# A change to a kernel

A Trainium2 kernel in raw Bass. Each change is traced through the code before it is run; then its result is given, and at the end why.

## The inputs

From the reference program:

~~~python
D_MODEL = 1024
BATCH = 1
SEQ = 256
DEPTH = 1
ATTN_HEADS = 8
ATTN_KV_HEADS = 2
ATTN_HEAD_DIM = 128
IDX_HEADS = 4
IDX_HEAD_DIM = 64
TOPK_MAX = 256
Q_BLOCK = 128
ROPE_THETA = 500000.0
ROPE_FRACTION = 4
SSD_EXPAND = 2
SSD_D_INNER = SSD_EXPAND * D_MODEL
SSD_HEAD_DIM = 64
SSD_HEADS = SSD_D_INNER // SSD_HEAD_DIM
SSD_GROUPS = 4
SSD_STATE = 128
SSD_CONV = 4
SSD_CHUNK = 128
SSD_CONV_CH = SSD_D_INNER + 2 * SSD_GROUPS * SSD_STATE
MEM_LEN = 256
MEM_HEADS = 4
MEM_HEAD_DIM = D_MODEL // MEM_HEADS
PEER_HEADS = 8
PEER_N_KEYS = 128
PEER_N_EXPERTS = PEER_N_KEYS * PEER_N_KEYS
PEER_KEY_DIM = 128
PEER_TOPK = 16
PEER_TOKEN_BLOCK = 128
N_BRANCHES = 2
EPS = 1e-6
IN_SPLIT_SIZES = (
    ATTN_HEADS * ATTN_HEAD_DIM,
    ATTN_KV_HEADS * ATTN_HEAD_DIM,
    ATTN_KV_HEADS * ATTN_HEAD_DIM,
    IDX_HEADS * IDX_HEAD_DIM,
    IDX_HEAD_DIM,
    IDX_HEADS,
    SSD_D_INNER,
    SSD_CONV_CH,
    SSD_HEADS,
    N_BRANCHES * D_MODEL,
)
GRID_W = 64
CTX_LEN = 256
def setup_inputs(seed=0):
    out = dict(first_inputs(seed))
    for name, value in second_inputs(seed + 1).items():
        if name != "x":
            out[name + "_2"] = value
    return out
def setup_inputs(seed=0):
    import zlib
    import numpy as np
    out = dict(_drawn_inputs(seed))
    spreads = {}
    factors = {'d_skip': 4.212,
     'ssd_norm_g': 3.249,
     'norm_cross_g': 7.531,
     'norm_mem_g': 6.914,
     'norm_ffn_g': 21.568,
     'norm_final_g': 7.733,
     'ctx_2': 47.303,
     'c_ctx_2': 30.348,
     'hg_norm_2': 11.442,
     'sgu_norm_g_2': 9.429,
     'sgu_norm_b_2': 50.197,
     'b_spatial_2': 10.561,
     'conv_b_2': 35.52,
     'norm_ffn_2': 5.251}
    for name, (base, spread) in spreads.items():
        noise = np.random.default_rng([zlib.crc32(name.encode()), seed]).standard_normal(out[name].shape)
        drawn = base * np.exp(spread * noise) if base else spread * noise
        out[name] = __import__('jax').numpy.asarray(drawn.astype(out[name].dtype))
    for name, factor in factors.items():
        out[name] = (out[name] * factor).astype(out[name].dtype)
    return out
~~~

## The kernel

This version passes the check below. Parts that the changes do not touch are left out, as marked.

~~~python
from contextlib import ExitStack
import numpy as np
import concourse.bass as bass
from concourse import mybir
P = 128
T = 256
TT = T // P
D = 1024
KC = D // P
EPS = 1e-6
TWO_PI = [6.28125, float(np.float32(2 * np.pi - 6.28125) // 2**-20 * 2**-20), 0.0]
TWO_PI[2] = float(2 * np.pi - TWO_PI[0] - TWO_PI[1])
# ... lines 13 to 15 left out
QH, KVH, DH = 8, 2, 128
# ... lines 17 to 20 left out
MH, MD = 4, 256
PH, PK, PTOP = 8, 128, 16
PSLOT = PH * PTOP
# ... lines 24 to 28 left out
U32 = mybir.dt.uint32
F32R = mybir.dt.float32r
I32 = mybir.dt.int32
ALU = mybir.AluOpType
ACT = mybir.ActivationFunctionType
# ... lines 34 to 40 stand in the diff
_n = 0
for _name, _count in SECTIONS:
    FIRST[_name] = _n
    _n += _count
RING = 4
N_RING = _n
EXP0 = FIRST["experts"]
EXPERTS = 2 * P
AFTER = EXP0 + EXPERTS
assert EXP0 % RING == 0 and EXPERTS % RING == 0 and N_RING % RING == 0
FRING = 6
# ... lines 52 to 55 left out
for _name, _w in [("ident", P), ("upto", P), ("ones", P), ("after", P), ("before", P), ("causal", P),
                  ("iota", P), ("freq", 24), ("iota16", 16)]:
# ... lines 58 to 64 left out
for _name, _w in [("g_mix", 8), ("g_cross", 8), ("g_mem", 8), ("g_ffn", 8), ("g_ssd", 16), ("conv_w", 96),
                  ("conv_b", 24), ("c2", 16), ("b_ada", 48), ("g_mix2", 8), ("g_ffn2", 8), ("taps", 198),
# ... lines 67 to 82 left out
class Banks:
    def __init__(self):
        self.fills = [0] * 8
        self.at = {}
        self.next = 0
    def job(self, *name, bank=None):
        b = self.next if bank is None else bank
        self.next = (b + 1) % 8
        self.fills[b] += 1
        self.at[name] = (b, self.fills[b])
    def loop(self, name, turns, width, banks=None):
        for j in range(width):
            self.job(name, j, bank=None if banks is None else banks[j])
        for j in range(width):
            self.fills[self.at[(name, j)][0]] += turns - 1
def plan_banks():
    B = Banks()
    B.start = {}
# ... lines 101 to 176 left out
            B.job("cw", b, t)
    for t in range(TT):
        for h in range(2):
            B.job("a3T", t, h)
    B.loop("pq", 2, 8)
# ... lines 182 to 191 stand in the diff
    for d in range(2):
        for t in range(TT):
            B.job("ce", d, t)
    for d in range(2):
        B.job("cH", d)
# ... lines 197 to 202 stand in the diff
    B.job("h0", bank=4)
    B.loop("h", 31, 4, banks=(5, 6, 7, 4))
    for u in range(3):
        B.job("he", u, bank=5 + u)
    B.next = 4
# ... lines 208 to 239 left out
    for b in range(2):
        for t in range(TT):
            B.job("w2", b, t)
# ... lines 243 to 246 left out
        for h in range(2):
            B.job("f", t, h, bank=2 * t + h)
    B.job("g0", bank=4)
    B.job("a0", bank=6)
    B.loop("ga", (FC - 2) // 2, 4, banks=(5, 7, 4, 6))
# ... lines 252 to 257 stand in the diff
    shape[axis] = n
    return ap.to_broadcast(shape)
class Count:
    def __init__(self, sem):
        self.sem, self.n = sem, 0
    def by(self, ins, n=1):
# ... lines 264 to 271 left out
def build(nc, A):
    B = plan_banks()
    with ExitStack() as ctx:
        where = {}
        def sb(name, shape, dt=F32):
            tensor = ctx.enter_context(nc.sbuf_tensor(name, shape, dt))
            where[name] = nc.sbuf_base - 4 * int(np.prod(shape[1:]))
            return tensor
        def over(name, below, offset, shape):
            return nc.alloc_sbuf_tensor_at(name, shape, F32R, offset=where[below] + 4 * offset)
        def sem(name):
            return ctx.enter_context(nc.semaphore(name))
        ps = ctx.enter_context(nc.psum_tensor("banks", [P, 8, 512], F32))
        bank_full = [sem(f"bank_full{b}") for b in range(8)]
        bank_free = [sem(f"bank_free{b}") for b in range(8)]
        ring = sb("weight_ring", [P, RING, 1024])
        w_hi = sb("weight_high", [P, 2, 1024], F32R)
        w_lo = sb("weight_rest", [P, 2, 1024], F32R)
        arena = sb("arena", [P, 32768])
        scratch = sb("scratch", [P, 2048])
        hres = sb("residual", [P, TT, D])
        actT = sb("act_feature_major", [P, KC, T])
        const = sb("const", [P, N_CONST])
# ... lines 295 to 301 stand in the diff
        gated_lo = over("gated_rest", "scratch", 1024, [P, 2, T])
        x3_hi = over("x3_high", "arena", 22528, [P, KC, T])
        x3_lo = over("x3_rest", "act_feature_major", 0, [P, KC, T])
        hidden_hi = over("hidden_high", "arena", 26624, [P, 2, T])
        hidden_lo = over("hidden_rest", "arena", 27136, [P, 2, T])
        h0 = sb("state_from_context", [P, 2, HH, P])
        mods = sb("modulation", [P, 48, 2])
        modsb = sb("modulation_sums", [P, 64])
        small = sb("small", [P, 1024])
        ring_loaded = [sem(f"ring_loaded{s}") for s in range(RING)]
        ffn_loaded = [sem(f"ffn_loaded{s}") for s in range(FRING)]
        tiles_begun = sem("tiles_begun")
# ... lines 314 to 319 left out
        out_done = sem("out_stored")
        names = """norm_sq norm_ms norm_root xn_ready act_ready rope_ready xbc_ready attn_masked attn_exp
            attn_prob dt_abs dt_l adt_ready acs_ready acs_exp seg_exp m_ready adtb_ready xdtd_ready y_ready
            mem_v merged_ready cl_ready cprob gate_sc gate_exp idx_ready onehot_ready p_ready silu_c
# ... lines 324 to 330 stand in the diff
            o, w = CONST[name]
            return const[:, o:o + w]
        def col(name):
            o, w = COLS[name]
            return cols[:, o:o + w]
# ... lines 336 to 338 left out
        def area(off, *dims):
            n = int(np.prod(dims))
            assert off + n <= 32768, (off, dims)
            v = arena[:, off:off + n]
            if len(dims) == 1:
                return v
            names_ = "abcd"[:len(dims)]
            return v.rearrange(f"p ({' '.join(names_)}) -> p {' '.join(names_)}",
                               **{k: d for k, d in zip(names_[1:], dims[1:])})
        def bank(name):
            return ps[:, B.at[name][0], :]
        def claim(name, turn=None):
            b, n = B.at[name]
            if turn is not None:
                nc.tensor.wait_ge(bank_free[b], turn + (n - 1))
            elif n > 1:
                nc.tensor.wait_ge(bank_free[b], n - 1)
            return ps[:, b, :]
        def filled(ins, name):
            ins.then_inc(bank_full[B.at[name][0]], 1)
        def arrived(eng, name, turn=None):
            b, n = B.at[name]
            eng.wait_ge(bank_full[b], n if turn is None else turn + n)
            return ps[:, b, :]
        def freed(eng, name, turn=None):
            b, n = B.at[name]
            eng.wait_ge(bank_free[b], n if turn is None else turn + n)
        def free(ins, name):
            ins.then_inc(bank_free[B.at[name][0]], 1)
# ... lines 368 to 393 left out
        MT = area(0, KC, T)
        MEMX = area(2048, TT, D)
        MKT = area(18432, KC, T)
        MV = area(20480, TT, D)
        MG = area(26624, KC, T)
        CQT = area(8192, KC, T)
        CL = area(0, 4, T)
        CPT = area(2048, 2, 4, T)
        COT = area(10240, KC, T)
        QPT = area(0, 16, T)
        SK = area(4096, TT, 16, P)
# ... lines 405 to 410 stand in the diff
        TOPIF = area(16896, 16, PTOP)
        SCV = area(17152, PH, PTOP)
# ... lines 413 to 419 stand in the diff
        CXT = area(22528, KC, T)
        CPJ = area(24576, TT, 1536)
        CLF = area(27648, TT, 1024)
        CKK = area(29696, TT, 1024)
        WT = area(0, P, T)
        FR = area(0, FRING, 1024)
# ... lines 426 to 437 left out
        OC = area(20480, TT, D)
        T512 = area(22528, 4, 512)
        GB = area(24576, 2, D)
        GBD = area(26624, 2, KC, P)
        FIN1 = area(0, D)
        R2 = area(4096, N_ROWS2)
        FIN2 = area(30720, D)
# ... lines 445 to 450 left out
        c2s = sb("silu_of_conditions", [P, KC, 2])
# ... lines 452 to 462 left out
        ident = C("ident")
        XN = scratch[:, :].rearrange("p (t d) -> p t d", t=TT)
        ONEHOT = scratch[:, :].rearrange("p (u v x n) -> p u v x n", u=2, v=4, x=2)
        GELU = scratch[:, 0:512].rearrange("p (b t) -> p b t", b=2)
        GATED = scratch[:, 1536:1792]
        CEX = CX
        KD = area(20480, 2, 512)
        KS = area(15360, HH, T)
        TOTE = modsb[:, 32:40]
        ZEROS = area(29696, 512)
        tsl = lambda t: slice(t * P, (t + 1) * P)
        hsl = lambda h: slice(h * P, (h + 1) * P)
        block = ctx.enter_context(nc.Block())
        @block.sync
        def _(sp):
            stream = A["stream"]
            for t in range(TT):
                sp.dma_start(hres[:, t, :], A["x"][0, t * P:(t + 1) * P, :]).then_inc(in_x, 16)
            sp.dma_start(const[:, :], A["const"]).then_inc(in_const, 16)
            sp.dma_start(cols[:, :], A["cols"]).then_inc(in_const, 16)
            sp.dma_start(rows[:, :], A["rows"].partition_broadcast(P)).then_inc(in_const, 16)
            sp.dma_start(small[:, 616:618].bitcast(I32), A["pos"]).then_inc(in_const, 16)
            def fetch(g, s):
                sp.dma_start(ring[:, s, :], stream[g]).then_inc(ring_loaded[s], 16)
            for s in range(RING):
                fetch(s, s)
            with sp.Fori(1, EXP0 // RING) as i:
                for s in range(RING):
                    sp.wait_ge(tiles_begun, i * RING + (s - RING + 2))
                    fetch(i * RING + s, s)
            for s in range(RING):
                sp.wait_ge(tiles_begun, EXP0 + s - RING + 2)
                fetch(EXP0 + s, s)
            with sp.Fori(1, EXPERTS // RING) as i:
                for s in range(RING):
                    sp.wait_ge(S["lo_ready"], i * RING + (s - RING + 1))
                    fetch(i * RING + (EXP0 + s), s)
            for s in range(RING):
                sp.wait_ge(S["lo_ready"], EXPERTS + s - RING + 1)
                fetch(AFTER + s, s)
            with sp.Fori(1, (N_RING - AFTER) // RING) as i:
                for s in range(RING):
                    sp.wait_ge(tiles_begun, i * RING + (EXP0 + 1 + s - RING + 2))
                    fetch(i * RING + (AFTER + s), s)
            sp.wait_ge(S["v_ready"], 1)
            for s in range(FRING):
                sp.dma_start(FR[:, s, :], stream[FFN0 + s]).then_inc(ffn_loaded[s], 16)
            with sp.Fori(1, N_FFN // FRING) as i:
                for s in range(FRING):
                    sp.wait_ge(S["hi_used"], i * FRING + (EXPERTS + s - FRING + 2))
                    sp.dma_start(FR[:, s, :], stream[i * FRING + (FFN0 + s)]).then_inc(ffn_loaded[s], 16)
            for t in range(TT):
                sp.wait_ge(S["out_ready"], t + 1)
                sp.dma_start(A["out"][0, t * P:(t + 1) * P, :], XN[:, t, :]).then_inc(out_done, 16)
            sp.wait_ge(out_done, 16 * TT)
        @block.gpsimd
        def _(pool):
            arrived(pool, ("oT", 1, 1))
# ... lines 521 to 523 left out
            arrived(pool, ("co", MH - 1))
            pool.dma_start(KEYS, A["keys"]).then_inc(in_keys, 16)
            for t in range(TT):
                pool.dma_start(CX[:, t, :], A["ctx"][0, t * P:(t + 1) * P, :]).then_inc(in_ctx, 16)
# ... lines 528 to 532 left out
            arrived(pool, ("x2T", 1, 1))
# ... lines 534 to 536 left out
            def split_rest(r, turn=None):
                s, e = r % FRING, EXPERTS + r
                n = 0 if turn is None else turn * 6
                pool.wait_ge(S["hi_ready"], n + (e + 1))
                pool.wait_ge(S["hi_used"], n + e)
                nc.gpsimd.tensor_tensor(w_lo[:, e % 2, :], FR[:, s, :], w_hi[:, e % 2, :],
                                        ALU.subtract).then_inc(S["ffn_down_lo_ready"], 1)
            with pool.Fori(0, (FC - 2) // 2) as i:
# ... lines 545 to 549 left out
        def _(pe):
            begun = [False]
            def mm(out, lhsT, rhs, start=True, stop=True):
                ins = nc.tensor.matmul(out, lhsT, rhs, start=start, stop=stop, skip_group_check=True)
                if begun[0]:
# ... lines 555 to 563 stand in the diff
                b = claim(job)
                for k, src in enumerate(pairs):
                    ins = nc.tensor.transpose(b[:, k * P:(k + 1) * P], src, ident)
                filled(ins, job)
            def token_block(sec, b, name, lhs):
                banks = [claim((name, b, t)) for t in range(TT)]
                for j in range(4):
                    w = weights(FIRST[sec] + 4 * b + j)
                    for t in range(TT):
                        for k in range(2):
                            ins = mm(banks[t], lhs[:, 2 * j + k, tsl(t)], w[:, k * 512:(k + 1) * 512],
                                     start=(j == 0 and k == 0), stop=(j == 3 and k == 1))
                        if j == 3:
                            filled(ins, (name, b, t))
            def feature_tile(g, job, rhs, turn=None, chunks=KC):
                b = claim(job, turn)
                for k in range(chunks):
                    if k % KC == 0:
                        w = weights(g + k // KC, turn)
                    ins = mm(b[:, 0:T], w[:, hsl(k % KC)], rhs[:, k, :], start=(k == 0), stop=(k == chunks - 1))
                filled(ins, job)
# ... lines 585 to 588 left out
            def norm_transposes(name, src, n):
                for t in range(TT):
                    pe.wait_ge(S["xn_ready"], n * TT + t + 1)
                    for h in range(2):
                        transposes((name, t, h), [src[:, t, hsl(4 * h + k)] for k in range(4)])
# ... lines 594 to 711 left out
                feature_tile(FIRST["cross_q"] + n, ("cq", n), actT)
# ... lines 713 to 724 left out
            for t in range(TT):
                pe.wait_ge(S["cprob"], t + 1)
                for m in range(TT):
                    transposes(("cP", t, m), [CL[:, h, tsl(m)] for h in range(MH)])
# ... lines 729 to 732 left out
            for h in range(MH):
                b = claim(("co", h))
                for c in range(2):
                    for m in range(TT):
                        ins = mm(b[:, c * T:(c + 1) * T], MV[:, m, h * MD + c * P:h * MD + (c + 1) * P],
                                 CPT[:, m, h, :], start=(m == 0), stop=(m == 1))
                filled(ins, ("co", h))
            for h in range(MH):
                freed(pe, ("co", h))
            for b in range(2):
                token_block("cross_out", b, "cw", COT)
            norm_transposes("a3T", XN, 4)
            features_ready("a3T")
            with pe.Fori(0, 2) as i:
                for j in range(8):
                    feature_tile(FIRST["peer_q"] + j, ("pq", j), actT, i)
            for j in range(8):
                freed(pe, ("pq", j), 1)
            pe.wait_ge(in_keys, 16)
            for t in range(TT):
                for q in range(4):
                    b = claim(("sk", t, q))
# ... lines 755 to 779 stand in the diff
                    b = claim(("ce", d, t))
                    far = (t == 0) if d == 0 else (t == 1)
                    ins = mm(b, tri, CLF[:, t, d * 512:(d + 1) * 512], start=True, stop=not far)
                    if far:
                        ins = mm(b, C("ones"), CLF[:, 1 - t, d * 512:(d + 1) * 512], start=False, stop=True)
                    filled(ins, ("ce", d, t))
            pe.wait_ge(S["ctx_kd"], 1)
            for d in range(2):
                b = claim(("cH", d))
                for h in range(HH):
                    for t in range(TT):
                        ins = mm(b[:, hsl(h)], CKK[:, t, d * 512 + h * P:d * 512 + (h + 1) * P],
                                 CPJ[:, t, 1024 + h * P:1024 + (h + 1) * P], start=(t == 0), stop=(t == 1))
                filled(ins, ("cH", d))
            for t in range(TT):
                for h in range(2):
# ... lines 796 to 807 stand in the diff
                    filled(ins, ("w", u))
            def split_tile(e, turn, n, high, rest, rest_ready, rest_count):
                more = 0 if turn is None else turn * n
                pe.wait_ge(S["hi_ready"], more + (e + 1))
                high(w_hi[:, e % 2, :]).then_inc(S["hi_used"], 1)
                pe.wait_ge(rest_ready, rest_count)
                return rest(w_lo[:, e % 2, :])
            def split_channels(e, job, hi, lo_, turn, n, rest_ready, rest_count):
                b = claim(job, turn)
                def high(w):
                    for k in range(KC):
                        mm(b[:, 0:T], w[:, hsl(k)], hi[:, k, :], start=(k == 0), stop=False)
                        ins = mm(b[:, 0:T], w[:, hsl(k)], lo_[:, k, :], start=False, stop=False)
                    return ins
                def rest(w):
                    for k in range(KC):
                        ins = mm(b[:, 0:T], w[:, hsl(k)], hi[:, k, :], start=False, stop=(k == KC - 1))
                    return ins
                filled(split_tile(e, turn, n, high, rest, rest_ready, rest_count), job)
            def split_sums(e, name, hi, lo_, turn, n, rest_ready, rest_count, last=False):
                def high(w):
                    for t in range(TT):
                        for h in range(2):
                            o = bank((name, t, h))
                            mm(o, hi[:, tsl(t)], w[:, h * 512:(h + 1) * 512], start=False, stop=False)
                            ins = mm(o, lo_[:, tsl(t)], w[:, h * 512:(h + 1) * 512], start=False, stop=False)
# ... lines 834 to 849 left out
            pe.wait_ge(S["a3_hi_ready"], 1)
# ... lines 851 to 943 left out
            def down(r, c, par, turn=None, last=False):
                n = 0 if turn is None else turn * 2
                pe.wait_ge(S["hidden_ready"], n + (c + 1))
# ... lines 947 to 953 left out
            pe.wait_ge(S["x3_lo_ready"], 1)
# ... lines 955 to 966 left out
        def _(act):
            step = Chain(act, S["act_step"])
            def func(out, in_, f, **kw):
                return nc.scalar.activation(out, in_, f, **kw)
            def evacuate(job, out, turn=None, f=ACT.Copy, src=None, **kw):
                b = arrived(act, job, turn)
                free(func(out, b if src is None else src(b), f, **kw), job)
            def norm(n, x, junk, ready=None):
                for t in range(TT):
# ... lines 976 to 979 left out
                    func(junk(t), x(t), ACT.Square, accum_out=stat[:, 0, n, t:t + 1]).then_inc(S["norm_sq"], 1)
# ... lines 981 to 984 left out
            def quarters(b):
                return b.rearrange("p (c t) -> p c t", c=4)
            norm(0, lambda t: hres[:, t, :], lambda t: XN[:, t, :], lambda t: act.wait_ge(in_x, 16 * TT))
# ... lines 988 to 994 left out
            func(DTL, DTS, ACT.Ln, bias=1.0).then_inc(S["dt_l"], 1)
            func(NEGA, row("a_log"), ACT.Exp).then_inc(S["neg_a"], 1)
# ... lines 997 to 1016 left out
            for t in range(TT):
                act.wait_ge(S["attn_masked"], t + 1)
                for h in range(QH):
                    ins = func(LG[t][:, h, :], LG[t][:, h, :], ACT.Exp, bias=smx[:, t, 1, h:h + 1],
                               scale=DH ** -0.5, accum_out=smx[:, t, 2, h:h + 1])
# ... lines 1022 to 1028 left out
            func(DTE, DTE, ACT.Exp).then_inc(S["acs_exp"], 1)
# ... lines 1030 to 1037 left out
            for k in range(TT * SG):
                for half in range(2):
                    freed(act, ("row", k // SG, k % SG, half))
                func(EM[:, k % 2], EM[:, k % 2], ACT.Exp).then_inc(S["seg_exp"], 1)
            norm(1, lambda t: MEMX[:, t, :], lambda t: XN[:, t, :], lambda t: act.wait_ge(in_mem, 16 * TT))
            norm(2, lambda t: YT_[:, t, :], lambda t: EM[:, :, :, :].rearrange("p u h l -> p (u h l)"),
                 lambda t: act.wait_ge(S["y_ready"], t + 1))
            for n in range(8):
                evacuate(("mk", n), MKT[:, n, :], src=lambda b: b[:, 0:T])
            for b in range(2):
                for t in range(TT):
                    evacuate(("mv", b, t), MV[:, t, b * 512:(b + 1) * 512])
            norm(3, lambda t: hres[:, t, :], lambda t: XN[:, t, :], lambda t: [freed(act, ("wo", b, t)) for b in range(2)])
            for n in range(8):
                evacuate(("cq", n), CQT[:, n, :], src=lambda b: b[:, 0:T])
            for t in range(TT):
                act.wait_ge(S["cl_ready"], t + 1)
                if t == 1:
                    arrived(act, ("cP", 0, 1))
                for p in range(2):
                    b = arrived(act, ("cl", t, p))
                    for c in range(2):
                        h = 2 * p + c
                        ins = func(CL[:, h, :], b[:, c * T:(c + 1) * T], ACT.Exp, bias=smx[:, t, 1, h:h + 1],
                                   scale=MD ** -0.5, accum_out=smx[:, t, 2, h:h + 1])
                    free(ins, ("cl", t, p))
                for m in range(TT):
                    evacuate(("cP", t, m), CPT[:, m, :, tsl(t)], src=quarters)
            for h in range(MH):
                evacuate(("co", h), COT[:, 2 * h:2 * h + 2, :], src=halves)
            norm(4, lambda t: hres[:, t, :], lambda t: XN[:, t, :], lambda t: [freed(act, ("cw", b, t)) for b in range(2)])
            func(c2s[:, :, :].rearrange("p k c -> p (k c)"), col("c2"), ACT.Silu).then_inc(S["silu_c"], 1)
            with act.Fori(0, 2) as i:
                for j in range(8):
                    evacuate(("pq", j), QPT[:, i * 8 + j, :], i, src=lambda b: b[:, 0:T])
# ... lines 1073 to 1083 stand in the diff
            act.wait_ge(S["ctx_abs"], 1)
            step(func(CLF, CLF, ACT.Exp, scale=-1.0))
            func(CLF, CLF, ACT.Ln, bias=1.0).then_inc(S["ctx_l"], 1)
            act.wait_ge(S["ctx_nk"], 1)
            func(CKK, CKK, ACT.Exp, scale=-1.0).then_inc(S["ctx_k"], 1)
            for d in range(2):
                for t in range(TT):
                    evacuate(("ce", d, t), CEX[:, t, d * 512:(d + 1) * 512], f=ACT.Exp)
            for d in range(2):
                evacuate(("cH", d), h0[:, d], src=quarters)
            def split_high(e, turn=None, n=8, rests=None):
                i_ = 0 if turn is None else turn
                if e < EXPERTS:
                    src, loaded, fills = ring[:, e % RING, :], ring_loaded[e % RING], (EXP0 + e) // RING + 1
                    per = 32
                else:
                    r = e - EXPERTS
                    src, loaded, fills = FR[:, r % FRING, :], ffn_loaded[r % FRING], r // FRING + 1
                    per = 16
                act.wait_ge(loaded, i_ * per + 16 * fills)
                if e > 1:
# ... lines 1105 to 1121 stand in the diff
                b = arrived(act, job, turn)
                act.wait_ge(S["p_ready"], (0 if turn is None else turn * 4) + a)
                free(func(GELU[:, a % 2, :], b[:, 0:T], ACT.Gelu), job)
                split_high(e, turn)
                if e + 1 < EXPERTS:
                    split_high(e + 1, turn)
            with act.Fori(0, 31) as i:
# ... lines 1129 to 1132 left out
            for t in range(TT):
                for h in range(2):
                    evacuate(("y", t, h), hres[:, t, h * 512:(h + 1) * 512])
            for t in range(TT):
                freed(act, ("y", t, 1))
            norm(6, lambda t: hres[:, t, :], lambda t: XN[:, t, :], lambda t: act.wait_ge(S["p_ready"], P))
            norm(7, lambda t: hres[:, t, :], lambda t: XN[:, t, :], lambda t: act.wait_ge(S["x2_ready"], 2))
            for b in range(3):
                for t in range(TT):
                    evacuate(("p", b, t), PJ[:, t, b * 512:(b + 1) * 512])
            for b in (3, 4):
                for t in range(TT):
                    evacuate(("p", b, t), PJ[:, t, b * 512:(b + 1) * 512], f=ACT.Silu)
            for b in (5, 6):
                for t in range(TT):
                    evacuate(("p", b, t), PJ[:, t, b * 512:(b + 1) * 512], f=ACT.Gelu)
            act.wait_ge(S["g_abs"], 1)
            step(func(LF, LF, ACT.Exp, scale=-1.0))
            func(LF, LF, ACT.Ln, bias=1.0).then_inc(S["g_l"], 1)
            act.wait_ge(S["g_nk"], 1)
            func(K2, K2, ACT.Exp, scale=-1.0).then_inc(S["g_k"], 1)
# ... lines 1154 to 1177 left out
            norm(8, lambda t: hres[:, t, :], lambda t: XN[:, t, :], lambda t: act.wait_ge(S["x3_ready"], 4))
# ... lines 1179 to 1181 left out
            func(x3_hi[:, :, :], actT[:, :, :], ACT.Copy).then_inc(S["x3_hi_ready"], 1)
# ... lines 1183 to 1202 left out
            norm(9, lambda t: hres[:, t, :], lambda t: XN[:, t, :], lambda t: act.wait_ge(S["x4_ready"], 4))
        @block.vector
        def _(dve):
            V = nc.vector
            step = Chain(dve, S["dve_step"])
            ts, tt, stt, cp = V.tensor_scalar, V.tensor_tensor, V.scalar_tensor_tensor, V.tensor_copy
            def signal(ins, name, wait=None):
                ins.then_inc(S[name], 1)
                if wait is not None:
                    dve.wait_ge(S[name], wait)
            def scale_rows(n, width, x, out, gain=None):
                dve.wait_ge(S["norm_sq"], 2 * n + 2)
                signal(ts(stat[:, 1, n, :], stat[:, 0, n, :], 1.0 / width, EPS, ALU.mult, ALU.add), "norm_ms")
                dve.wait_ge(S["norm_root"], n + 1)
                step(V.reciprocal(stat[:, 3, n, :], stat[:, 2, n, :]))
                for t in range(TT):
                    signal(ts(out(t), x(t), stat[:, 3, n, t:t + 1], None, ALU.mult), "xn_ready")
# ... lines 1220 to 1295 left out
            for t in range(TT):
# ... lines 1297 to 1304 left out
                for n in range(TOPK // 8):
                    src = sc if n == 0 else left
# ... lines 1307 to 1427 left out
            def top16(groups, src, work, val, idx):
# ... lines 1429 to 1436 left out
                for g in groups:
                    ins = V.max(val(g)[:, 8:16], work(g))
                step(ins)
                for g in groups:
                    ins = V.max_index(idx(g)[:, 8:16], val(g)[:, 8:16], work(g))
# ... lines 1442 to 1450 left out
            def best_pairs(t):
                v = TOPV.rearrange("p (h x) k -> p h x k", x=2)
                step(tt(CAND.rearrange("p h (i j) -> p h i j", j=PTOP), bc(v[:, :, 0, :], 3, PTOP),
                        bc(v[:, :, 1, :], 2, PTOP), ALU.add))
                top16(range(PH), lambda g: CAND[:, g, :], lambda g: CAND2[:, g, :], lambda g: SCV[:, g, :],
                      lambda g: sciu[:, g, :])
                flat = sciu.rearrange("p h k -> p (h k)")
                ts(ciau[:, 0, :], flat, 4, None, ALU.logical_shift_right)
                ts(ciau[:, 1, :], flat, 15, None, ALU.bitwise_and)
                step(cp(TOPIF, idxu))
                step(cp(CIAF, ciau))
                num = TOPIF.rearrange("p (h x) k -> p h x k", x=2)
                oh4 = OH.rearrange("p (h k j) -> p h k j", h=PH, k=PTOP)
                oh3 = OH.rearrange("p (s j) -> p s j", j=PTOP)
# ... lines 1465 to 1489 stand in the diff
                signal(stt(lf, f, -1.0, f, ALU.mult, ALU.max), names[0])
                dve.wait_ge(S[names[1]], 1)
                signal(stt(nk, f, 0.0, lf, ALU.max, ALU.add), names[2])
                signal(stt(lf, f, 0.0, lf, ALU.min, ALU.subtract), names[3], 1)
            for b in range(3):
                for t in range(TT):
                    freed(dve, ("cp", b, t))
            gate_logs(CPJ[:, :, 0:1024], CLF, CKK, ("ctx_abs", "ctx_l", "ctx_nk", "ctx_f"))
            dve.wait_ge(S["ctx_k"], 1)
            for d in range(2):
                for t in range(TT):
                    freed(dve, ("ce", d, t))
# ... lines 1502 to 1512 stand in the diff
                for u in range(2):
# ... lines 1514 to 1520 stand in the diff
                i_ = 0 if turn is None else turn
                src = ring[:, e % RING, :] if e < EXPERTS else FR[:, (e - EXPERTS) % FRING, :]
                dve.wait_ge(S["hi_ready"], i_ * n + (e + 1))
                if e > 1:
                    dve.wait_ge(S["hi_used"], i_ * n + e)
                tt(w_lo[:, e % 2, :], src, w_hi[:, e % 2, :], ALU.subtract).then_inc(S[ready], 1)
# ... lines 1527 to 1533 left out
            for e in range(2):
                split_rest(e, "lo_ready")
# ... lines 1536 to 1538 left out
            def gate_row(a, turn=None):
                n = 0 if turn is None else turn * 4
                row_ = WT[:, a, :] if turn is None else WT[:, turn * 4 + a, :]
                split_product(GATED, gated_hi[:, a % 2, :], gated_lo[:, a % 2, :], GELU[:, a % 2, :], row_,
                              S["gated_made"], n * 2 + (2 * a + 2), "p_ready")
            gate_row(0)
            split_rest(2, "lo_ready")
            with dve.Fori(0, 31) as i:
# ... lines 1547 to 1652 left out
            tt(x3_lo[:, :, :], actT[:, :, :], x3_hi[:, :, :], ALU.subtract).then_inc(S["x3_lo_ready"], 1)
# ... lines 1654 to 1670 left out
            def hidden_channels(value_job, c, par, turn=None):
# ... lines 1672 to 1677 left out
                tt(hidden_lo[:, par, :], HF, hidden_hi[:, par, :], ALU.subtract).then_inc(S["hidden_ready"], 1)
# ... lines 1679 to 1700 left out
def token_tiles(w):
    n = w.shape[1] // 512
    return w.reshape(4, 2, P, n, 512).transpose(3, 0, 2, 1, 4).reshape(4 * n, P, 1024)
def feature_tiles(w):
    n = w.shape[1] // P
    return w.reshape(KC, P, n, P).transpose(2, 1, 0, 3).reshape(n, P, 1024)
# ... lines 1707 to 1730 left out
        up = pos >= mid
        span[:, 0, m] = np.where(up, (u >= mid) & (u <= pos), (u > pos) & (u < mid))
        span[:, 1, m] = np.where(up, (u >= mid) & (u < pos), (u >= pos) & (u < mid))
        same = s // (2 * w) == t // (2 * w)
# ... lines 1735 to 1739 left out
def kernel(**inputs):
# ... lines 1741 to 1746 left out
    tok = np.concatenate([q, k, iq, ik, v, iw, dt, np.zeros((D, 2048 - 1892), np.float32)], axis=1)
    ws = a["w_ssd_branch"][0]
    wa, ws0, ws1 = feature_tiles(a["w_attn_branch"][0]), feature_tiles(ws[:1024]), feature_tiles(ws[1024:])
    merge = np.stack([wa, ws0, ws1], axis=1).reshape(24, P, 1024)
    kv = a["w_cross_kv"][0]
    w2 = a["w_in_2"][0]
    ut = a["peer_u"][0].reshape(P, P, KC, P).transpose(0, 3, 2, 1).reshape(P, P, 1024)
    vt = a["peer_v"][0].reshape(P, P, 1024)
# ... lines 1755 to 1764 stand in the diff
    stream = np.concatenate(parts, axis=0)
    assert stream.shape[0] == N_RING + N_FFN
    cols = np.zeros((P, N_COLS), np.float32)
    pc = chunk_columns
    conv = a["conv_w"][0][:, 0, :].T.reshape(24, P, 4).transpose(1, 0, 2).reshape(P, 96)
    taps = a["conv_w_2"][0].reshape(9, FC, P).transpose(2, 1, 0).reshape(P, 198)
    cc = np.stack([pc(a["c_2"][0]), pc(a["c_ctx_2"])], axis=2).reshape(P, 16)
    for name, val in [("g_mix", pc(a["norm_mix_g"][0])), ("g_cross", pc(a["norm_cross_g"][0])),
                      ("g_mem", pc(a["norm_mem_g"][0])), ("g_ffn", pc(a["norm_ffn_g"][0])),
                      ("g_ssd", pc(a["ssd_norm_g"][0])), ("conv_w", conv), ("conv_b", pc(a["conv_b"][0])),
                      ("c2", cc), ("b_ada", pc(a["b_ada_2"][0])), ("g_mix2", pc(a["norm_mix_2"][0])),
                      ("g_ffn2", pc(a["norm_ffn_2"][0])), ("taps", taps), ("fconv_b", pc(a["conv_b_2"][0])),
# ... lines 1777 to 1780 left out
    arrays = {
        "stream": stream, "x": a["x"], "mem": a["mem"], "ctx": a["ctx_2"], "const": const, "cols": cols,
# ... lines 1783 to 1797 left out
~~~

## The check

Each version is built for the chip and then run in the instruction-level simulator with its race detector on. The run must end, and the outputs must be finite and agree with the reference within bounds. A version can fail by a data race, a semaphore race, a deadlock, NaN or inf, wrong values, a read of memory that it has not written, or a refusal by the build. The simulator fills memory that was never written with NaN and refuses most reads of bytes that still belong to an earlier tile.

## Change 1, to the kernel above

~~~diff
--- before.py
+++ after.py
@@ -34,7 +34,8 @@
 AX = mybir.AxisListType
 SECTIONS = [
     ("in_tok", 16), ("in_xbc", 24), ("in_z", 16), ("in_gate", 16), ("mem_k", 8), ("mem_v", 8), ("merge", 24),
-    ("w_out", 8), ("cross_q", 8), ("cross_out", 8), ("peer_q", 16), ("ada", 48), ("ctx", 12),
+    ("w_out", 8), ("cross_q", 8), ("cross_out", 8), ("peer_q", 16), ("ada0", 16), ("ctx", 12),
+    ("ada1", 32),
     ("experts", 2 * P), ("in2", 28), ("out2", 8),
 ]
 FIRST = {}
@@ -182,10 +183,11 @@
     for t in range(TT):
         for q in range(4):
             B.job("sk", t, q)
-    B.loop("ada", 3, 2)
     for t in range(TT):
         for h in range(2):
             B.job("cT", t, h)
+    free_banks = [(B.next + n) % 8 for n in range(4)]
+    B.loop("ad0", 1, 8, banks=2 * free_banks)
     for b in range(3):
         for t in range(TT):
             B.job("cp", b, t)
@@ -197,6 +199,7 @@
     for t in range(TT):
         for h in range(2):
             B.job("y", t, h, bank=2 * t + h)
+    B.loop("ad1", 2, 8, banks=(4, 5, 6, 7, 4, 5, 6, 7))
     for t in range(TT):
         B.job("eTr", t, bank=6 + t)
     B.loop("w", T // 8, 2, banks=(4, 5))
@@ -252,6 +255,8 @@
     B.job("ge", bank=5)
     B.job("ae", bank=7)
     return B
+ADA_ORDER = [(0, 0), (1, 0), (0, 1), (2, 0), (1, 1), (3, 0), (2, 1), (3, 1)]
+ADA_JOB = {jk: n for n, jk in enumerate(ADA_ORDER)}
 def bc(ap, axis, n):
     ap = ap.unsqueeze(axis)
     shape = list(ap.shape)
@@ -295,7 +300,7 @@
         cols = sb("cols", [P, N_COLS])
         rows = sb("rows", [P, N_ROWS])
         stat = sb("stat", [P, 4, 10, TT])
-        slots = sb("expert_slots", [P, 3, T])
+        slots = sb("expert_slots", [P, 4, T])
         a3_hi = over("a3_high", "residual", 0, [P, KC, T])
         a3_lo = over("a3_rest", "act_feature_major", 0, [P, KC, T])
         gated_hi = over("gated_high", "scratch", 512, [P, 2, T])
@@ -324,7 +329,7 @@
             ctx_abs ctx_l ctx_nk ctx_f ctx_k ctx_kd rope_arg rope_sin x2_ready g_abs g_l g_nk g_logf g_k
             g_kd g_H z_made o_ms o_root v_ready oc_ready gdiag x3_ready ffn_conv ffn_gelu x4_ready
             out_ready act_step dve_step zeros_ready neg_a y_seeded a3_hi_ready a3_lo_ready x3_hi_ready
-            x3_lo_ready hi_ready hi_used lo_ready ffn_lo_ready ffn_down_lo_ready gated_made hidden_ready
+            x3_lo_ready hi_ready hi_used lo_ready ffn_lo_ready ffn_down_lo_ready column_ready square_made slots_negated gated_made hidden_ready
             hidden_made""".split()
         S = {n: sem(n) for n in names}
         def C(name):
@@ -405,6 +410,7 @@
         SK2 = area(8192, 16, P)
         CAND = area(10240, PH, 256)
         CAND2 = area(12288, PH, 256)
+        ADA = small[0:2, :].rearrange("p (b n) -> p b n", b=2)
         OH = area(14336, 2048)
         TOPV = area(16384, 16, PTOP)
         TOPI = area(16640, 16, PTOP)
@@ -413,7 +419,7 @@
         SCI = area(17280, PH, PTOP)
         CIA = area(17408, 2, P)
         CIAF = area(17664, 2, P)
-        EAB = area(17920, 3, P)
+        EAB = area(31744, TT, 3, P)
         SMX = area(18304, 8)
         KEYS = area(18432, 16, P)
         CX = area(20480, TT, D)
@@ -555,9 +561,9 @@
                     ins.then_inc(tiles_begun, 1)
                     begun[0] = False
                 return ins
-            def weights(g, turn=None):
+            def weights(g, turn=None, per=8):
                 s, n = g % RING, g // RING
-                pe.wait_ge(ring_loaded[s], 16 * (n + 1) if turn is None else turn * 32 + 16 * (n + 1))
+                pe.wait_ge(ring_loaded[s], 16 * (n + 1) if turn is None else turn * (16 * per // RING) + 16 * (n + 1))
                 begun[0] = True
                 return ring[:, s, :]
             def transposes(job, pairs):
@@ -755,25 +761,34 @@
                     for j in range(4):
                         ins = mm(b[:, hsl(j)], QPT[:, 4 * q + j, tsl(t)], KEYS[:, 4 * q + j, :])
                     filled(ins, ("sk", t, q))
+            norm_transposes("cT", XN, 5)
+            fills = lambda turn: None if turn is None else turn * 2
+            def modulation(name, turn=None):
+                def rows_(j):
+                    b = claim((name, ADA_JOB[j, 0]), fills(turn))
+                    for m in range(4):
+                        w = weights(FIRST[name.replace("ad", "ada")] + 4 * j + m, turn, 16)
+                        for k in range(2):
+                            ins = mm(b[0:2, :], c2s[:, 2 * m + k, :], w[:, k * 512:(k + 1) * 512],
+                                     start=(m == 0 and k == 0), stop=(m == 3 and k == 1))
+                    filled(ins, (name, ADA_JOB[j, 0]))
+                def turned(j):
+                    freed(pe, (name, ADA_JOB[j, 0]), fills(turn))
+                    b = claim((name, ADA_JOB[j, 1]), fills(turn))
+                    for k in range(4):
+                        ins = mm(b[:, 2 * k:2 * k + 2], ADA[:, j % 2, hsl(k)], ident[0:2, 0:2])
+                    filled(ins, (name, ADA_JOB[j, 1]))
+                rows_(0)
+                for j in range(1, 4):
+                    rows_(j)
+                    turned(j - 1)
+                turned(3)
             pe.wait_ge(S["silu_c"], 1)
-            with pe.Fori(0, 3) as i:
-                for u in range(2):
-                    b = claim(("ada", u), i)
-                    for j in range(8):
-                        s = (FIRST["ada"] + 8 * u + j) % RING
-                        n = (FIRST["ada"] + 8 * u + j) // RING
-                        pe.wait_ge(ring_loaded[s], i * 64 + 16 * (n + 1))
-                        begun[0] = True
-                        for k in range(KC):
-                            ins = mm(b[:, 2 * j:2 * j + 2], ring[:, s, hsl(k)], c2s[:, k, :],
-                                     start=(k == 0), stop=(k == KC - 1))
-                    filled(ins, ("ada", u))
-            norm_transposes("cT", XN, 5)
+            modulation("ad0")
             pe.wait_ge(S["act_ready"], 4)
             for b in range(3):
                 token_block("ctx", b, "cp", CXT)
             pe.wait_ge(S["ctx_f"], 1)
-            begun[0] = True
             for d in range(2):
                 tri = C("after") if d == 0 else C("before")
                 for t in range(TT):
@@ -796,12 +811,17 @@
                     b = claim(("y", t, h))
                     ins = mm(b, ident, hres[:, t, h * 512:(h + 1) * 512], start=True, stop=False)
             ins.then_inc(S["y_seeded"], 1)
+            with pe.Fori(0, 2) as i:
+                modulation("ad1", i)
+            begun[0] = True
             for t in range(TT):
                 pe.wait_ge(S["idx_ready"], t + 1)
-                transposes(("eTr", t), [EAB[:, x, :] for x in range(3)])
+                transposes(("eTr", t), [EAB[:, t, x, :] for x in range(3)])
             with pe.Fori(0, T // 8) as i:
                 for u in range(2):
                     pe.wait_ge(S["onehot_ready"], i * 2 + (u + 1))
+                    if u == 0:
+                        pe.wait_ge(S["column_ready"], i + 1)
                     b = claim(("w", u), i)
                     for v in range(4):
                         ins = mm(b[:, hsl(v)], ONEHOT[:, u, v, 1, :], ONEHOT[:, u, v, 0, :])
@@ -1073,11 +1093,16 @@
             for t in range(TT):
                 for q in range(4):
                     evacuate(("sk", t, q), SK[:, t, 4 * q:4 * q + 4, :], src=quarters)
-            with act.Fori(0, 3) as i:
-                for u in range(2):
-                    evacuate(("ada", u), mods[:, bass.ds(i * 16 + 8 * u, 8), :], i,
-                             src=lambda b: b[:, 0:16].rearrange("p (n c) -> p n c", c=2))
             norm(5, lambda t: CX[:, t, :], lambda t: XN[:, t, :], lambda t: act.wait_ge(in_ctx, 16 * TT))
+            def modulation(name, turn=None):
+                twice = None if turn is None else turn * 2
+                for n, (j, turned) in enumerate(ADA_ORDER):
+                    if turned:
+                        at = mods[:, 4 * j:4 * j + 4, :] if turn is None else mods[:, bass.ds(turn * 16 + (16 + 4 * j), 4), :]
+                        evacuate((name, n), at, twice, src=lambda b: b[:, 0:8].rearrange("p (n c) -> p n c", c=2))
+                    else:
+                        evacuate((name, n), ADA[:, j % 2, :], twice, src=lambda b: b[0:2, :])
+            modulation("ad0")
             for b in range(3):
                 for t in range(TT):
                     evacuate(("cp", b, t), CPJ[:, t, b * 512:(b + 1) * 512])
@@ -1105,17 +1130,37 @@
                     act.wait_ge(S["hi_used"], i_ * n + (e - 1))
                     act.wait_ge(*(rests or (S["lo_ready"], i_ * 8 + (e - 1))))
                 func(w_hi[:, e % 2, :], src, ACT.Copy).then_inc(S["hi_ready"], 1)
-            act.wait_ge(S["y_seeded"], 1)
-            func(a3_hi[:, :, :], actT[:, :, :], ACT.Copy).then_inc(S["a3_hi_ready"], 1)
+            for t in range(TT):
+                if t == 1:
+                    act.wait_ge(S["y_seeded"], 1)
+                    func(a3_hi[:, :, :], actT[:, :, :], ACT.Copy).then_inc(S["a3_hi_ready"], 1)
+                    with act.Fori(0, 2) as i:
+                        modulation("ad1", i)
+                act.wait_ge(S["gate_sc"], t + 1)
+                func(EAB[:, t, 2, :], EAB[:, t, 2, :], ACT.Exp).then_inc(S["gate_exp"], 1)
+            for t in range(TT):
+                evacuate(("eTr", t), slots[:, 0:3, tsl(t)], src=lambda b: b[:, 0:384].rearrange("p (x n) -> p x n", x=3))
+            act.wait_ge(S["slots_negated"], 1)
+            def columns(turn):
+                for v in range(4):
+                    ins = func(ONEHOT[:, 0, v, 1, :], C("iota"), ACT.Square,
+                               bias=slots[:, 3, bass.ds(turn * 8 + v, 1)])
+                ins.then_inc(S["square_made"], 1)
+                act.wait_ge(S["square_made"], turn + 1)
+                func(ONEHOT[:, 0, :, 1, :], ONEHOT[:, 0, :, 1, :], ACT.Relu, scale=-1.0,
+                     bias=1.0).then_inc(S["column_ready"], 1)
+            def dense(turn):
+                for u in range(2):
+                    evacuate(("w", u), WT[:, :, bass.ds(turn * 8 + 4 * u, 4)].rearrange("p n v -> p v n"), turn,
+                             src=quarters)
+            columns(0)
             split_high(0)
             split_high(1)
-            for t in range(TT):
-                act.wait_ge(S["gate_sc"], t + 1)
-                func(EAB[:, 2, :], EAB[:, 2, :], ACT.Exp).then_inc(S["gate_exp"], 1)
-                evacuate(("eTr", t), slots[:, :, tsl(t)], src=lambda b: b[:, 0:384].rearrange("p (x n) -> p x n", x=3))
-            with act.Fori(0, T // 8) as i:
-                for u in range(2):
-                    evacuate(("w", u), WT[:, :, bass.ds(i * 8 + 4 * u, 4)].rearrange("p n v -> p v n"), i, src=quarters)
+            with act.Fori(0, T // 8 - 1) as i:
+                arrived(act, ("w", 0), i)
+                columns(i + 1)
+                dense(i)
+            dense(T // 8 - 1)
             func(GELU[:, 0, :], arrived(act, ("h0",))[:, 0:T], ACT.Gelu).then_inc(bank_free[4], 1)
             split_high(2)
             def expert_row(a, e, job, turn=None):
@@ -1465,25 +1510,22 @@
                 for x in range(2):
                     step(tt(oh3, bc(CIAF[:, x, :], 2, PTOP), bc(C("iota16"), 1, P), ALU.is_equal))
                     step(tt(oh4, oh4, bc(num[:, :, x, :], 2, PTOP), ALU.mult))
-                    step(V.tensor_reduce(EAB[:, x, :], oh3, AX.X, ALU.add))
+                    step(V.tensor_reduce(EAB[:, t, x, :], oh3, AX.X, ALU.add))
             def gates(t):
-                g3 = EAB[:, 2, :].rearrange("p (h k) -> p h k", h=PH)
+                g3 = EAB[:, t, 2, :].rearrange("p (h k) -> p h k", h=PH)
                 signal(tt(g3, SCV, bc(SCV[:, :, 0], 2, PTOP), ALU.subtract), "gate_sc")
                 dve.wait_ge(S["gate_exp"], t + 1)
                 step(V.tensor_reduce(SMX, g3, AX.X, ALU.add))
                 step(V.reciprocal(SMX, SMX))
                 signal(tt(g3, g3, bc(SMX, 2, PTOP), ALU.mult), "idx_ready")
+            scale_rows(5, D, lambda t: CX[:, t, :], lambda t: XN[:, t, :])
             best_keys(0)
-            for u in range(2):
-                freed(dve, ("ada", u), 2)
-            step(tt(mods[:, :, :], mods[:, :, :], bc(col("b_ada"), 2, 2), ALU.add))
+            freed(dve, ("ad0", ADA_JOB[3, 1]))
+            step(tt(mods[:, 0:16, :], mods[:, 0:16, :], bc(col("b_ada")[:, 0:16], 2, 2), ALU.add))
             stt(modsb[:, 0:8], mods[:, 8:16, 0], 1.0, col("g_mix2"), ALU.add, ALU.mult)
             stt(modsb[:, 8:16], mods[:, 8:16, 1], 1.0, col("g_mix2"), ALU.add, ALU.mult)
-            stt(modsb[:, 16:24], mods[:, 32:40, 0], 1.0, col("g_ffn2"), ALU.add, ALU.mult)
-            cp(modsb[:, 24:32], mods[:, 24:32, 0])
             cp(modsb[:, 40:48], mods[:, 0:8, 0])
             step(cp(modsb[:, 48:56], mods[:, 0:8, 1]))
-            scale_rows(5, D, lambda t: CX[:, t, :], lambda t: XN[:, t, :])
             features("cT", CXT, modsb[:, 8:16], modsb[:, 48:56])
             best_pairs(0)
             def gate_logs(f, lf, nk, names):
@@ -1502,11 +1544,15 @@
             signal(tt(CKK, CKK, CEX, ALU.mult), "ctx_kd")
             gates(0)
             best_keys(1)
-            arrived(dve, ("eTr", 0))
             best_pairs(1)
             gates(1)
+            freed(dve, ("ad1", ADA_JOB[3, 1]), 2)
+            step(tt(mods[:, 16:48, :], mods[:, 16:48, :], bc(col("b_ada")[:, 16:48], 2, 2), ALU.add))
+            stt(modsb[:, 16:24], mods[:, 32:40, 0], 1.0, col("g_ffn2"), ALU.add, ALU.mult)
+            cp(modsb[:, 24:32], mods[:, 24:32, 0])
             for t in range(TT):
                 freed(dve, ("eTr", t))
+            ts(slots[:, 3, :], slots[:, 1, :], -1.0, None, ALU.mult).then_inc(S["slots_negated"], 1)
             dve.wait_ge(S["a3_hi_ready"], 1)
             tt(a3_lo[:, :, :], actT[:, :, :], a3_hi[:, :, :], ALU.subtract).then_inc(S["a3_lo_ready"], 1)
             with dve.Fori(0, T // 8) as i:
@@ -1514,7 +1560,8 @@
                     dve.wait_ge(bank_full[B.at[("w", u)][0]], i + (B.at[("w", u)][1] - 1))
                     for v in range(4):
                         s = lambda x: slots[:, x, bass.ds(i * 8 + (4 * u + v), 1)]
-                        ts(ONEHOT[:, u, v, 1, :], C("iota"), s(1), None, ALU.is_equal)
+                        if u == 1:
+                            ts(ONEHOT[:, u, v, 1, :], C("iota"), s(1), None, ALU.is_equal)
                         ins = ts(ONEHOT[:, u, v, 0, :], C("iota"), s(0), s(2), ALU.is_equal, ALU.mult)
                     ins.then_inc(S["onehot_ready"], 1)
             def split_rest(e, ready, turn=None, n=8):
@@ -1755,10 +1802,11 @@
     up = a["w_up_2"][0]
     gt, at = feature_tiles(up[:, FF:]), feature_tiles(up[:, :FF])
     dn = a["w_down_2"][0].reshape(FC, P, 1024)
+    ada = token_tiles(a["w_ada_2"][0])
     parts = [token_tiles(tok), feature_tiles(xbc), token_tiles(z), feature_tiles(gate), feature_tiles(kv[:, :1024]),
              token_tiles(kv[:, 1024:]), merge, token_tiles(a["w_out"][0]), feature_tiles(a["w_cross_q"][0]),
-             token_tiles(a["w_cross_out"][0]), feature_tiles(a["w_peer_q"][0]), feature_tiles(a["w_ada_2"][0]),
-             token_tiles(w2[:, :1536]),
+             token_tiles(a["w_cross_out"][0]), feature_tiles(a["w_peer_q"][0]), ada[:16],
+             token_tiles(w2[:, :1536]), ada[16:],
              ut[0:1], np.stack([ut[1:], vt[:-1]], axis=1).reshape(254, P, 1024), vt[-1:],
              token_tiles(w2), token_tiles(a["w_out_2"][0]),
              gt[0:1], at[0:1], np.stack([gt[1:], at[1:], dn[:-1]], axis=1).reshape(63, P, 1024), dn[-1:]]
~~~

### Trace

1. Hunks in order.
 - SECTIONS: "ada" 48 becomes "ada0" 16, "ctx" 12, "ada1" 32; total unchanged.
 - plan_banks: "ad0" takes 8 jobs on four free banks, "ad1" 8 jobs on banks 4 to 7 for two turns.
 - ADA_ORDER and ADA_JOB are new.
 - `slots` grows to 4 rows; three semaphores are added.
 - `ADA = small[0:2, :]` as 2 x 512; EAB moves to arena 31744 with a TT dimension.
 - `weights` gets `per`.
 - PE: cT transposes first, `modulation("ad0")`, `begun[0] = True` removed before "ce" and placed after the "ad1" loop, and a `column_ready` wait in the w loop.
 - ACT: `modulation`, gate exps, `columns`, `dense`.
 - DVE: `scale_rows(5)` earlier, split bias sums, negated slots, columns only for u=1.
 - Host: ada as token tiles, reordered.

2. Host order. `token_tiles` gives tile 4b+j with columns 512b and chunks 2j, 2j+1. PE uses `c2s[:, 2 * m + k, :]` against half k of tile 4j+m, which agrees. `ada[:16]` holds features 0 to 2047, mods 0 to 15. "ad1" turn 1, j=3 writes mods 16+16+12 = 44 to 47. All 48 are covered, and the stream order matches SECTIONS.

3. Shapes. The row product has lhsT [128,2], rhs [128,512], out [2,512], one bank. The turn has lhsT [2,128], rhs `ident[0:2, 0:2]`, out [128,2] at column 2k; each group is single and only clears has_written bits, so nothing accumulated is lost. Legal.

4. Banks. For "ad1" on bank 4, jobs 0 and 4 have counts n and n+1, and the total added is 4. The claim for job 0 at turn 1 waits for 2+(n-1), which is both turn-0 frees. PE order is rows 0, rows 1, turned 0, rows 2, turned 1, rows 3, turned 2, turned 3, the same as ADA_ORDER. The "ad0" banks are those cT does not hold. Counts close.

5. Can ADA be overwritten before PE reads it? Rows 2 goes to half 0 after ACT has passed `arrived` of turned 0, and PE has then read half 0. Rows 0 of the next turn comes after turned 2. Closed. Other users of `small` late in this phase are in lines left out; the printed `pos` columns 616:618 are for rope.

6. EAB: 31744+768 = 32512, within 32768, and CKK ends at 31744. ACT's `dense` writes WT over EAB only after w products, which PE issues after both eTr transposes; matmuls complete in order. Closed.

7. Ring loads. In "ad1" one turn takes 16 tiles, 4 per slot, so 64 per turn: `16 * per // RING` = 64. Closed.

8. Columns. ACT computes (iota - slot)^2 then Relu(1 - x), which is exact for integers and equals is_equal. The reads after ACT's writes are held by `act.wait_ge(S["square_made"], turn + 1)`. `columns(i + 1)` follows `arrived(act, ("w", 0), i)`, so PE has read block u=0. PE's turn i waits for `column_ready` i+1. `dense(i)` does not wait on anything of turn i+1, so no cycle. `slots_negated` comes after both eTr frees, so row 3 is written first. Closed.

9. ACT between gates: `gates(0)` needs gate_exp 1, given before `y_seeded` is awaited. PE reaches y and "ad1" without needing `gates(1)`. DVE waits for "ad1" after `gates(1)`, whose exp ACT gives after "ad1". No cycle.

10. What does the moved `begun[0] = True` attach to? `mm` adds `ins.then_inc(tiles_begun, 1)` when the flag is set and then clears it. Formerly the next `mm` was in the Python-unrolled "ce" loop: exactly one extra increment, the reason for the `+ 1` in `i * RING + (EXP0 + 1 + s - RING + 2)`. Now the flag follows the "ad1" loop. The eTr jobs go through `transposes`, which calls `nc.tensor.transpose`, not `mm`, so the flag stays set. The next `mm` is `mm(b[:, hsl(v)], ONEHOT[:, u, v, 1, :], ...)` at u=0, v=0, inside `pe.Fori(0, T // 8)`. That body is emitted once and executed 32 times, so its increment fires 32 times.

11. Numbers. Before w, tiles_begun = EXP0. After w turn 0 it is EXP0+1, which satisfies SP's last expert prefill wait (s=3). After turn 31 it is EXP0+32, where the constants expect EXP0+1. ACT's early `split_high(0)` and `(1)` need fetches gated at EXP0-2 and EXP0-1, so this stage neither hangs nor goes wrong. The expert stage is gated by lo_ready and does not look at the surplus.

12. After the experts SP fetches AFTER+0 to AFTER+3 into slots 0 to 3 and enters `Fori(1, (N_RING - AFTER) // RING)`, i = 1 to 8. For i=1, s=0 the wait is EXP0+3. Its purpose is that tile AFTER+1 has begun, hence AFTER+0 has been read. The count is already EXP0+32, so it passes at once, and AFTER+4 is sent to slot 0 while AFTER+0 may still be landing and PE has not read it. In the middle, i=4, s=0 waits for EXP0+15, also open. The largest wait, i=8, s=3, is EXP0+34. Waits up to EXP0+32 are all open, so about 30 fetches go into four slots with no order against PE's in2 reads.

13. Could anything else order them? SP waits for nothing else in that loop. The Trainium skill's DMA page says that two DMAs through one engine are not ordered without the completion semaphore, and SP does not wait on ring_loaded. AFTER+4 and AFTER+8 to slot 0 are therefore also unordered writes. They share ring_loaded[0], so PE's wait there can be met by mixed increments, a secondary semaphore race; the values in in2 would also be wrong.

14. Forecast. The surplus of 31 increments occurs on every schedule. The first conflict is the overwriting DMAs into the weight ring, issued before PE reaches in2's waits, so a data race should come ahead of the semaphore race on ring_loaded and of wrong values.

Verdict before the run: it fails with a data race (chance of passing: 4 in 100).

### Result

The version failed with a data race.

~~~text
RaceCondition: Single-core race (core 0)
WRITE(weight_ring) without proper synchronization with prior op WRITE(weight_ring) that updates ring_loaded0 to 1888, but this WRITE only waited on ring_loaded0 >= 1872. Both are SDMA packets (numbered per (queue, engine) ring, over the whole run, in the order their producers registered them): prior is packets on HWDGE queue of SP (qSPDynamicHW) engines 0,1,2,3,4,5,6,7,8,9,10,11,12,13,14,15 (#474 on engine 0); current is packets on HWDGE queue of SP (qSPDynamicHW) engines 0,1,2,3,4,5,6,7,8,9,10,11,12,13,14,15 (#478 on engine 0): same ring (engine 0), but no packet from #474 up to (not includin [cut]
Prior Instruction I-169 :  SP DMACopy wait:S[lo_ready]>=253 out=[dt.float32@weight_ring_set:[[4096, 128], [1, 1024]]] in=[dt.float32@in_stream_set+61341696:[[1024, 128], [1, 1024]]] queue=qSPDynamicHW mode=Copy oob_is_err=True cce_op=AluOpType.bypass single_packet=False ant_dge_precooked=True  update:S[ring_loaded0]+=16
Current Instruction I-192 :  SP DMACopy out=[dt.float32@weight_ring_set:[[4096, 128], [1, 1024]], R64[SP_bcreg0_lo:SP_bcreg0_hi]] in=[dt.float32@in_stream_set:R[SP_tmp_190][[1024, 128], [1, 1024]], R64[SP_bcreg0_lo:SP_bcreg0_hi]] queue=qSPDynamicHW mode=Copy oob_is_err=True cce_op=AluOpType.bypass single_packet=False ant_dge_precooked=True  update:S[ring_loaded0]+=16
~~~

## Trying a fix

Step 10 found it: the flag reaches the `mm` inside the 32-turn w loop. In the message, current I-192 waited only on ring_loaded0 >= 1872 while prior I-169, at lo_ready >= 253, brings 1888. One straight-line increment after "ad1" is needed; `transposes` can carry it.

~~~diff
--- before.py
+++ after.py
@@ -571,4 +571,7 @@
                 for k, src in enumerate(pairs):
                     ins = nc.tensor.transpose(b[:, k * P:(k + 1) * P], src, ident)
+                    if begun[0]:
+                        ins.then_inc(tiles_begun, 1)
+                        begun[0] = False
                 filled(ins, job)
             def token_block(sec, b, name, lhs):
~~~

The first eTr transpose now adds the one extra increment, after the last "ada1" product, and clears the flag before the w loop. The count is EXP0+1, as SP's last prefill wait and the in2 waits expect. Printed `weights` calls are followed by `mm`, so other transposes gain nothing. The wait for idx_ready needs no later expert tile, so no cycle arises. The remaining risk is a hidden fault, chiefly a left-out user of `small` beside ADA. Chance of passing: 82 in 100.

The patched version passed the check.

The pass confirms one straight-line increment after "ad1" and, as a whole, the rest of the change; the patched version was not run on a chip. It cures the fault and keeps the whole change. SP's s=3 prefill, which waits for EXP0+1, stands behind `idx_ready`, as it already did in change 1, since the first eTr transpose carries the release. That no left-out user of `small` meets ADA was a forecast, and the run shows none. No other printed place needs mending.

## Why change 1 failed

The deciding rule is in the code: the releases that `tiles_begun` counts must equal the tiles begun plus the one that the constants allow for. Before the change the flag was taken by the first "ce" `mm`, in a Python loop, so it fired once. The Trainium skill's DMA page adds that a shared queue or engine does not order the writes of two DMAs; the later one has to be issued after a wait for the first one's completion. A chip would be harmed too (not run): unread tiles are overwritten.

The trace in hindsight. The forecast was right. Steps 10 and 12 decided it, and both hold: the first follows the flag into the repeated body, the second names the AFTER+0 and AFTER+4 writes to slot 0. Recounted, the waits run from EXP0+3 to EXP0+34, and exactly 30 fetches are open at EXP0+32. Steps 12 to 14 also rest on left-out "in2" and expert lines, and step 5 leaves other users of `small` open. The patched version clears the checker on that and on the banks, order and columns of steps 4 to 9. The mixed increments on `ring_loaded` of step 13 have the same cause, and the check reports none in the patched version.

To carry over. When a build-time flag adds a semaphore increment to the next emitted instruction, and a change moves the flag, find which instruction takes it and whether that one sits in a hardware loop. Then recount every wait whose constant assumed a single increment.
